# A change to a kernel

A Trainium2 kernel in Tile. Each change is traced through the code before it is run; then its result is given, and at the end why.

## The inputs

From the reference program:

~~~python
D_MODEL = 1024
BATCH = 1
SEQ = 1024
DEPTH = 2
DEC_BATCH = 1
DEC_SEQ = 1024
PAST_LEN = 128
GRID_W = 64
HEAD_DIM = 64
N_MIXERS = 4
GROUP_W = D_MODEL // N_MIXERS
N_HEADS_G = GROUP_W // HEAD_DIM
N_KV = 2
REP = N_HEADS_G // N_KV
KV_W = N_KV * HEAD_DIM
D_MIX = N_MIXERS * GROUP_W
RWKV_DECAY_RANK = 64
RWKV_A_RANK = 64
RWKV_SHIFT_W = 3 * GROUP_W + RWKV_DECAY_RANK + RWKV_A_RANK
LRU_C = 8.0
LRU_BLOCKS = 4
LRU_BLK = GROUP_W // LRU_BLOCKS
CONV_W = 4
CONV_LEFT = 2
Q_BLOCK = 128
WINDOW = 128
ROPE_THETA = 10000.0
NORM_EPS = 1e-6
GN_EPS = 64e-5
NEG = -1e30
A_W = RWKV_SHIFT_W + GROUP_W
B_W = GROUP_W + 2 * KV_W + GROUP_W
C_W = 2 * GROUP_W
D_W = GROUP_W + 2 * KV_W + GROUP_W
D_IN = A_W + B_W + C_W + D_W
kernel_name = "hybrid_bidir_parallel_heads_encoder"
_drawn_inputs = setup_inputs
def setup_inputs(seed: int = 0) -> dict:
    key = jax.random.key(seed)
    ks = jax.random.split(key, 24)
    L, G = DEPTH, GROUP_W
    nrm = lambda k, s: jax.random.normal(k, s, jnp.float32)
    a_target = jax.random.uniform(ks[20], (L, 2, G), jnp.float32, 0.9, 0.999)
    a_base = a_target ** (1.0 / LRU_C)
    lam = jnp.log(a_base) - jnp.log1p(-a_base)
    return {
        "x_prompt": nrm(ks[0], (BATCH, SEQ, D_MODEL)),
        "x_sample": nrm(ks[1], (DEC_BATCH, DEC_SEQ, D_MODEL)),
        "norm_g": 1.0 + 0.02 * nrm(ks[2], (L, D_MODEL)),
        "w_in": nrm(ks[3], (L, D_MODEL, D_IN)) * D_MODEL ** -0.5,
        "w_out": nrm(ks[4], (L, D_MIX, D_MODEL)) * D_MIX ** -0.5,
        "rwkv_shift": jax.random.uniform(ks[5], (L, 2, RWKV_SHIFT_W), jnp.float32, 0.0, 0.5),
        "rwkv_w0": jax.random.uniform(ks[6], (L, 2, G), jnp.float32, -6.0, 1.0),
        "rwkv_w_up": 0.1 * nrm(ks[7], (L, 2, RWKV_DECAY_RANK, G)),
        "rwkv_a0": 0.5 * nrm(ks[8], (L, 2, G)),
        "rwkv_a_up": 0.5 * RWKV_A_RANK ** -0.5 * nrm(ks[9], (L, 2, RWKV_A_RANK, G)),
        "rwkv_k_k": 0.85 + 0.02 * nrm(ks[10], (L, G)),
        "rwkv_k_a": 1.0 + 0.02 * nrm(ks[11], (L, G)),
        "rwkv_r_k": 0.1 * nrm(ks[12], (L, N_HEADS_G, HEAD_DIM)),
        "rwkv_ln_g": 1.0 + 0.02 * nrm(ks[13], (L, G)),
        "rwkv_ln_b": 0.02 * nrm(ks[14], (L, G)),
        "attn_q_norm": 1.0 + 0.02 * nrm(ks[15], (L, HEAD_DIM)),
        "attn_k_norm": 1.0 + 0.02 * nrm(ks[16], (L, HEAD_DIM)),
        "lru_conv_w": CONV_W ** -0.5 * nrm(ks[17], (L, CONV_W, G)),
        "lru_conv_b": 0.02 * nrm(ks[18], (L, G)),
        "lru_gate_w": LRU_BLK ** -0.5 * nrm(ks[19], (L, 2, 2, LRU_BLOCKS, LRU_BLK, LRU_BLK)),
        "lru_gate_b": 0.02 * nrm(ks[21], (L, 2, 2, G)),
        "lru_lambda": lam,
        "swa_sink": nrm(ks[22], (L, N_HEADS_G)),
        "final_g": 1.0 + 0.02 * nrm(ks[23], (D_MODEL,)),
    }
def setup_inputs(seed=0):
    import zlib
    import numpy as np
    out = dict(_drawn_inputs(seed))
    spreads = {}
    factors = {'rwkv_w_up': 3.346,
     'rwkv_k_k': 6.481,
     'rwkv_k_a': 5.482,
     'rwkv_ln_g': 7.083,
     'rwkv_ln_b': 6.307,
     'attn_q_norm': 8.0,
     'attn_k_norm': 8.0,
     'lru_gate_b': 26.206,
     'swa_sink': 6.403,
     'final_g': 8.435}
    for name, (base, spread) in spreads.items():
        noise = np.random.default_rng([zlib.crc32(name.encode()), seed]).standard_normal(out[name].shape)
        drawn = base * np.exp(spread * noise) if base else spread * noise
        out[name] = __import__('jax').numpy.asarray(drawn.astype(out[name].dtype))
    for name, factor in factors.items():
        out[name] = (out[name] * factor).astype(out[name].dtype)
    return out
~~~

## The kernel

This version passes the check below. Parts that the changes do not touch are left out, as marked.

~~~python
import math
from contextlib import ExitStack
import concourse.bass as bass
import concourse.tile as tile
from concourse import mybir
from concourse._compat import with_exitstack
F32 = mybir.dt.float32
F32R = mybir.dt.float32r
I32 = mybir.dt.int32
AF = mybir.ActivationFunctionType
ALU = mybir.AluOpType
AX = mybir.AxisListType
PSUM = bass.MemoryType.PSUM
DRAM = bass.MemoryType.DRAM
T = 1024
D = 1024
DEPTH = 2
ND = D // 128
NT = T // 128
CH = 64
NCH = T // CH
HT = T // 2
HC = NCH // 2
A_OFF, B_OFF, C_OFF, D_OFF = 0, 1152, 1920, 2432
ZA, ZB, ZD, ZC, ZN = 0, 7, 11, 15, 17
SC = -0.5 * math.exp(-0.5)
KEXP = 0.5 * CH * math.exp(-0.5)
LN2 = math.log(2.0)
R_NORM, R_SH0, R_SH1, R_W0, R_A0, R_KK, R_KA, R_RK = 0, 8, 15, 22, 26, 30, 32, 34
R_LNG, R_LNB, R_CW, R_CB, R_GB, R_LAM, R_ALL = 36, 38, 40, 48, 50, 58, 62
X_C0, X_HW0, X_HA0, X_KA2, X_RK, X_HGB, X_LA, X_NLA, X_ALL = 0, 7, 11, 15, 17, 19, 27, 31, 35
BUFS = {"halo": 2, "tp": 7, "ar": 4, "y": 2, "e": 7, "h": 16, "oh": 16}
class Trunk:
    def __init__(self, ctx, tc, w):
        self.tc, self.nc, self.w = tc, tc.nc, w
        pool = lambda name, bufs, **kw: ctx.enter_context(tc.tile_pool(name=name, bufs=bufs, **kw))
        self.const = pool("const", 1)
        self.par = pool("par", 2)
        self.smp = pool("small", 2)
        self.wp = pool("w", 2)
        self.pjp = pool("pj", 2, space=PSUM)
        self.pxp = pool("px", 3, space=PSUM)
        self.pap = pool("pa", 3, space=PSUM)
        self.drp = pool("dr", 1, space=DRAM)
        self.n = 0
    def nm(self, s):
        self.n += 1
        return f"{s}_{self.n}"
    def t(self, pool, tag, shape=(128, HT), dt=F32, **kw):
        if tag in BUFS:
            kw["bufs"] = BUFS[tag]
        return pool.tile(list(shape), dt, tag=tag, name=self.nm(tag), **kw)
    def small(self, s, shape, dt=F32):
        return self.t(self.smp, s, shape, dt)
    def px(self, shape=(128, 512)):
        return self.t(self.pxp, "px", shape)
    def pa(self, shape=(128, 512)):
        return self.t(self.pap, "pa", shape)
    def pj(self, shape=(128, 512)):
        return self.t(self.pjp, "pj", shape)
    def load(self, out, src):
        self.nc.sync.dma_start(out=out, in_=src)
    def mm(self, out, lhsT, rhs, start=True, stop=True, skip=False):
        if skip:
            self.nc.tensor.matmul(out=out, lhsT=lhsT, rhs=rhs, start=start, stop=stop, skip_group_check=True)
        else:
            self.nc.tensor.matmul(out=out, lhsT=lhsT, rhs=rhs, start=start, stop=stop)
    def load_consts(self):
        nc, w, c = self.nc, self.w, self.const
        self.ident = c.tile([128, 128], F32, name="ident")
        self.load(self.ident, w["c_ident"])
        self.identr = c.tile([128, 128], F32R, name="identr")
        nc.vector.tensor_copy(out=self.identr, in_=self.ident)
        self.ident2 = c.tile([128, CH], F32, name="ident2")
        self.load(self.ident2[0:64], w["c_ident"][0:64, 0:64])
        self.load(self.ident2[64:128], w["c_ident"][0:64, 0:64])
        self.bb = c.tile([128, 128], F32, name="bb")
        self.load(self.bb, w["c_bb"])
        self.bones = c.tile([128, 2], F32, name="bones")
        self.load(self.bones, w["c_bones"])
        self.ones = c.tile([128, 64], F32, name="ones")
        nc.vector.memset(self.ones, 1.0)
        self.onesr = c.tile([128, 128], F32R, name="onesr")
        nc.vector.tensor_copy(out=self.onesr, in_=self.ones[:, 0:1].to_broadcast([128, 128]))
        self.gmask = c.tile([128, 2, 2, CH], F32, name="gmask")
        self.load(self.gmask, w["c_gmask"])
        self.rst = [c.tile([128, NT], F32, name=f"rst{s}") for s in range(2)]
        self.smask = c.tile([128, HT], F32, name="smask")
        nc.vector.memset(self.smask, 1.0)
        nc.vector.memset(self.smask.rearrange("p (c t) -> p c t", t=CH)[:, :, 0:1], 0.0)
        self.cb = c.tile([128, 4], F32, name="cb")
# ... lines 92 to 94 left out
    def load_layer(self, l):
        nc, w = self.nc, self.w
        L = {"l": l}
        rows = self.t(self.par, "rows", (R_ALL, 128))
        def put(r, src):
            self.load(rows[r:r + src.shape[0], :], src)
        v1 = lambda a: a.rearrange("(k p) -> k p", p=128)
# ... lines 102 to 116 left out
        pt = self.px((128, R_ALL))
# ... lines 118 to 139 left out
        v.reciprocal(out=sp[:, 3], in_=sp[:, 3])
# ... lines 141 to 158 left out
        return L
    def rsqrt(self, x, shape, tag):
        v = self.nc.vector
        y = self.small(tag + "y", shape)
        t = self.small(tag + "t", shape)
        v.tensor_scalar(out=t.bitcast(I32), in0=x.bitcast(I32), scalar1=1, scalar2=None, op0=ALU.logical_shift_right)
        v.tensor_scalar(out=y.bitcast(I32), in0=t.bitcast(I32), scalar1=-1, scalar2=0x5F3759DF, op0=ALU.mult,
                        op1=ALU.add)
        for _ in range(3):
            v.scalar_tensor_tensor(out=t, in0=y, scalar=-0.5, in1=y, op0=ALU.mult, op1=ALU.mult)
            v.tensor_tensor(out=t, in0=t, in1=x, op=ALU.mult)
            v.scalar_tensor_tensor(out=y, in0=t, scalar=1.5, in1=y, op0=ALU.add, op1=ALU.mult)
        return y
    def rms_stat(self, acc, st):
        nc = self.nc
        pst = self.px((128, NT))
        for i in range(NT):
            self.mm(pst[:, i:i + 1], acc[:, 128 * i:128 * i + 128], self.ones[:, 0:1])
        ms = self.small("ms", (128, NT))
        nc.vector.tensor_scalar(out=ms, in0=pst, scalar1=1.0 / D, scalar2=1e-6, op0=ALU.mult, op1=ALU.add)
        r = self.rsqrt(ms, (128, NT), "rms")
        nc.vector.tensor_copy(out=st, in_=r)
    def add_sq(self, pool, acc, x, first):
        nc = self.nc
        if first:
            nc.scalar.activation(out=acc, in_=x, func=AF.Square)
        else:
            sq = self.t(pool, "sq")
            nc.scalar.activation(out=sq, in_=x, func=AF.Square)
            nc.gpsimd.tensor_tensor(out=acc, in0=sq, in1=acc, op=ALU.add)
    def split(self, src, hi, lo):
        self.nc.scalar.copy(out=hi, in_=src)
        self.nc.vector.tensor_tensor(out=lo, in0=src, in1=hi.bitcast(F32), op=ALU.subtract)
    def load_x_first(self, x, xdram, st):
        nc = self.nc
        with self.tc.tile_pool(name=self.nm("xf"), bufs=2) as pool:
# ... lines 195 to 216 left out
        for half in range(2):
# ... lines 218 to 236 left out
    def proj(self, wsrc, c0, h, cb):
        nc = self.nc
        ps = [self.pj() for _ in range(2)]
# ... lines 240 to 253 left out
        for half in range(2):
            cb(half, ps[half])
    def proj_store(self, pool, wsrc, c0, h, dst):
        def cb(half, p):
            m = self.t(pool, "m2")
            self.nc.scalar.copy(out=m, in_=p)
            self.load(dst[:, HT * half:HT * half + HT], m)
        self.proj(wsrc, c0, h, cb)
    def proj_gate(self, pool, wsrc, c0, h, dst):
        def cb(half, p):
            m = self.t(pool, "m2")
            self.nc.scalar.activation(out=m, in_=p, func=AF.Tanh, scale=0.5)
            self.nc.vector.scalar_tensor_tensor(out=m, in0=m, scalar=1.0, in1=p, op0=ALU.add, op1=ALU.mult)
            self.load(dst[:, HT * half:HT * half + HT], m)
        self.proj(wsrc, c0, h, cb)
    def a_load(self, pool, zd, blk, hf, L, tag):
# ... lines 270 to 282 left out
        return o
    def tok(self, dst, src):
        p = self.pa((128, HC, CH))
        for j in range(HC):
            for hs in (slice(0, 64), slice(64, 128)):
                self.mm(p[hs, j], src(j)[hs], self.ident[hs, hs])
        self.nc.scalar.copy(out=dst, in_=p)
    def a_stage(self, pool, zd, bd, p, hf, L, S):
        nc, par, x = self.nc, L["par"], L["x"]
        col = lambda t, i: t[:, i:i + 1]
        H = [slice(0, 64), slice(64, 128)]
# ... lines 294 to 300 left out
        sq = self.t(pool, "tp")
# ... lines 302 to 309 left out
        nc.scalar.copy(out=ex, in_=rs.unsqueeze(3).to_broadcast([128, 4, 2, 64]))
# ... lines 311 to 316 left out
        P = {"vt": vt, "k": k, "r": r, "kk": kk}
# ... lines 318 to 331 left out
    def a_prep_dir(self, pool, p, d, k, r, wa, kk, L, P):
# ... lines 333 to 336 left out
        H = [slice(0, 64), slice(64, 128)]
        tp = lambda: self.t(pool, "tp")
        th, tau = tp(), tp()
        for (b0, dst, bias) in ((0, th, X_HW0), (64, tau, X_HA0)):
# ... lines 341 to 357 left out
        ar = self.t(pool, "ar", (128, HC, 3, CH))
# ... lines 359 to 400 left out
    def a_inverse(self, pool, P):
# ... lines 402 to 404 left out
        NL = [P["nl", 0], P["nl", 1]]
# ... lines 406 to 409 left out
        sq = lambda t: t.rearrange("p n t -> p (n t)")[0:64, 0:1024].rearrange("p (s t) -> p s t", t=32)
# ... lines 411 to 413 left out
        nc.scalar.copy(out=m[0:32], in_=n0[0:32])
# ... lines 415 to 432 left out
        B = [(slice(64 * h, 64 * h + 32), slice(64 * h + 32, 64 * h + 64)) for h in range(2)]
        px = self.pa((128, HC, 32))
# ... lines 435 to 440 left out
        po = self.pa((128, HC, 32))
# ... lines 442 to 451 left out
    def a_post(self, pool, P, hf, S):
        nc = self.nc
        H = [slice(0, 64), slice(64, 128)]
        for d in range(2):
# ... lines 456 to 458 left out
            for g in range(2):
                xq = xs[:, 512 * g:512 * g + 512].rearrange("p (n x t) -> p n x t", x=2, t=CH)
                na, kt = P["na", d, g], P["kt", d, g]
                pf = self.pa((128, 4, 2, CH))
                for j in range(4):
                    for hs in H:
                        self.mm(pf[hs, j], nl[hs, 4 * g + j, 0], na[hs, j])
                nc.scalar.copy(out=xq, in_=pf)
                for (i, dst) in ((0, kt), (1, ar[:, 4 * g:4 * g + 4, 1:3])):
                    pw = self.pa((128, 4, 2, CH))
                    for j in range(4):
                        for hs in H:
                            self.mm(pw[hs, j], xq[hs, j, i], nl[hs, 4 * g + j, 1:3])
                    fl = lambda t: t.rearrange("p n x t -> p n (x t)")
                    nc.vector.tensor_tensor(out=fl(dst), in0=fl(dst), in1=fl(pw), op=ALU.subtract)
        vt = P["vt"]
        for d in range(2):
            pz = self.pa((128, HC, CH))
            for c in range(HC):
                for hs in H:
                    self.mm(pz[hs, c], P["kt", d, c // 4][hs, c % 4, 1], vt[hs, c])
            for g in range(2):
                c0 = HC * hf + 4 * g
                if d == 0:
                    nc.scalar.copy(out=S["z"][c0 // 4][:, :, 0], in_=pz[:, 4 * g:4 * g + 4])
                else:
                    nc.scalar.copy(out=S["z"][(12 - c0) // 4][:, ::-1, 1], in_=pz[:, 4 * g:4 * g + 4])
        py = self.pa((128, HC, CH))
        for d in range(2):
            for c in range(HC):
                for hs in H:
                    self.mm(py[hs, c], P["kt", d, c // 4][hs, c % 4, 0], vt[hs, c], start=d == 0 and c == 0,
                            stop=d == 1, skip=True)
        y = self.t(pool, "y", (128, HC, CH))
        nc.scalar.copy(out=y, in_=py)
        S["y", hf] = y
    def a_steps(self, S):
        nc = self.nc
        H = [slice(0, 64), slice(64, 128)]
        z = lambda i: S["z"][i // 4][:, i % 4]
        am = lambda d, c: S["am", d, c // HC][:, c % HC]
        for i in range(1, NCH - 1):
            zp = self.pa((128, 2, CH))
            for d in range(2):
                c = NCH - 1 - i if d else i
                for hs in H:
                    self.mm(zp[hs, d], am(d, c)[hs, 2], z(i - 1)[hs, d])
            nc.vector.tensor_tensor(out=z(i), in0=z(i), in1=zp, op=ALU.add)
        for hf in range(2):
            py = self.pa((128, HC, CH))
            first = True
            for j in range(HC):
                c = HC * hf + j
                for d, i in ((0, c - 1), (1, NCH - 2 - c)):
                    if i >= 0:
                        for hs in H:
                            self.mm(py[hs, j], am(d, c)[hs, 1], z(i)[hs, d], start=first, stop=True, skip=True)
                        first = False
            y = S["y", hf]
            nc.vector.tensor_tensor(out=y, in0=y, in1=py, op=ALU.add)
    def a_out(self, pool, S, p, L, bd, od):
        nc, par = self.nc, L["par"]
        b3 = lambda t: t.unsqueeze(2).to_broadcast([128, HC, CH])
        for hf in range(2):
            y = S["y", hf]
            mu = self.small("mu", (128, HC))
            nc.vector.tensor_reduce(out=mu, in_=y, axis=AX.X, op=ALU.add)
            nc.vector.tensor_scalar(out=mu, in0=mu, scalar1=1.0 / CH, scalar2=None, op0=ALU.mult)
            nc.vector.tensor_tensor(out=y, in0=y, in1=b3(mu), op=ALU.subtract)
            sq = self.t(pool, "tp", (128, HC, CH))
            nc.scalar.activation(out=sq, in_=y, func=AF.Square)
            va = self.small("va", (128, HC))
            nc.vector.tensor_reduce(out=va, in_=sq, axis=AX.X, op=ALU.add)
            nc.vector.tensor_scalar(out=va, in0=va, scalar1=1.0 / CH, scalar2=64e-5, op0=ALU.mult, op1=ALU.add)
            rs = self.rsqrt(va, (128, HC), "gn")
            nc.vector.tensor_tensor(out=y, in0=y, in1=b3(rs), op=ALU.mult)
            pt = self.pa((128, HC, CH))
            for j in range(HC):
                for hs in (slice(0, 64), slice(64, 128)):
                    self.mm(pt[hs, j], y[hs, j], self.ident[hs, hs])
            o = sq.rearrange("p c t -> p (c t)")
            nc.scalar.activation(out=o, in_=pt.rearrange("p c t -> p (c t)"), func=AF.Identity,
                                 scale=par[:, R_LNG + p:R_LNG + p + 1], bias=par[:, R_LNB + p:R_LNB + p + 1])
            yf = y.rearrange("p c t -> p (c t)")
            self.load(yf, bd[hf])
            nc.gpsimd.tensor_tensor(out=o, in0=o, in1=yf, op=ALU.add)
            self.load(od[:, HT * hf:HT * hf + HT], o)
    def mixer_a(self, zd, L, od):
        with self.tc.tile_pool(name=self.nm("a"), bufs=1) as pool:
# ... lines 548 to 550 left out
            L = dict(L, up=up)
            for p in range(2):
                S = {"z": [self.t(pool, f"z{q}", (128, 4, 2, CH)) for q in range(4)]}
                bd = [self.t(self.drp, "bd", (128, HT), bufs=4) for _ in range(2)]
                for hf in range(2):
                    self.a_stage(pool, zd, bd[hf], p, hf, L, S)
                self.a_steps(S)
                self.a_out(pool, S, p, L, bd, od[p])
    def mixer_c(self, zd, L, od):
        nc, par, x = self.nc, L["par"], L["x"]
        col = lambda t, i: t[:, i:i + 1]
        with self.tc.tile_pool(name=self.nm("c"), bufs=1) as pool:
            big = lambda tag, bufs=1: self.t(pool, tag, (128, T), bufs=bufs)
            gw = self.t(pool, "gw", (128, 4, 2, 128))
            nc.gpsimd.memset(gw, 0.0)
            for q in range(2):
                self.load(gw[64 * q:64 * q + 64, :, :, 64 * q:64 * q + 64],
# ... lines 568 to 610 left out
    def rope_table(self, pool, L, i):
        nc = self.nc
        rope = self.t(pool, "b", (128, 2, NT, 64))
        self.load(rope, self.w["c_rope"])
        rt = self.t(pool, "b", (128, 2, NT, 64))
        g = L["gn"][:, i]
        nc.vector.tensor_tensor(out=rt[:, 0], in0=rope[:, 0], in1=g.unsqueeze(1).to_broadcast([128, NT, 64]),
                                op=ALU.mult)
        gs = g.rearrange("p (h two k) -> p h two k", two=2, k=16)
        o = rt[:, 1].rearrange("p n (h two k) -> p n h two k", two=2, k=16)
        r = rope[:, 1].rearrange("p n (h two k) -> p n h two k", two=2, k=16)
        for a in range(2):
            nc.vector.tensor_tensor(out=o[:, :, :, a, :], in0=r[:, :, :, a, :],
                                    in1=gs[:, :, 1 - a, :].unsqueeze(1).to_broadcast([128, NT, 2, 16]), op=ALU.mult)
        return rt
    def head_norm_rope(self, pool, x, nt, nh, t0, rt):
        nc = self.nc
        n = nt * nh
        f = x.rearrange("p n h j -> p (n h) j")
        sq = self.t(pool, "b", (128, n, 64))
        nc.scalar.activation(out=sq, in_=f, func=AF.Square)
        ss = self.small("hss", (128, n))
        nc.vector.tensor_reduce(out=ss, in_=sq, axis=AX.X, op=ALU.add)
        nc.vector.tensor_scalar(out=ss, in0=ss, scalar1=1.0 / 64, scalar2=1e-6, op0=ALU.mult, op1=ALU.add)
        rs = self.rsqrt(ss, (128, n), "hn")
        nc.vector.tensor_tensor(out=f, in0=f, in1=rs.unsqueeze(2).to_broadcast([128, n, 64]), op=ALU.mult)
        t2 = sq.rearrange("p (n h) (b two k) -> p n h b two k", h=nh, two=2, k=16)
        xs = x.rearrange("p n h (b two k) -> p n h b two k", two=2, k=16)
        sn = rt[:, 1, t0:t0 + nt].rearrange("p n (b two k) -> p n b two k", two=2, k=16)
        for hh in range(nh):
            for a in range(2):
                nc.gpsimd.tensor_tensor(out=t2[:, :, hh, :, a, :], in0=xs[:, :, hh, :, 1 - a, :],
                                        in1=sn[:, :, :, a, :], op=ALU.mult)
        nc.vector.tensor_tensor(out=x, in0=x, in1=rt[:, 0, t0:t0 + nt].unsqueeze(2).to_broadcast([128, nt, nh, 64]),
                                op=ALU.mult)
        nc.vector.tensor_tensor(out=f, in0=f, in1=sq, op=ALU.add)
    def to_tokens(self, raws, dst, n, ps):
        nc = self.nc
        w = 128 * len(raws)
        for i0 in range(0, NT, n):
            p = ps()
            for j in range(n):
                for b, raw in enumerate(raws):
                    nc.tensor.transpose(out=p[:, w * j + 128 * b:w * j + 128 * b + 128],
                                        in_=raw[:, 128 * (i0 + j):128 * (i0 + j) + 128], identity=self.ident)
            nc.scalar.copy(out=dst(i0), in_=p[:, 0:w * n])
    def diag(self, out, x):
        n = x.shape[1]
        self.nc.gpsimd.tensor_tensor(out=out, in0=self.ident.unsqueeze(1).to_broadcast([128, n, 128]),
                                     in1=x.unsqueeze(2).to_broadcast([128, n, 128]), op=ALU.mult)
    def put_max(self, pool, mr, qb, ps):
        for r in range(2):
            for half in range(2):
                dg = self.t(pool, "e", (128, 4, 128), F32R)
                self.diag(dg, mr[:, r, 4 * half:4 * half + 4].bitcast(F32))
                p = ps()
                self.mm(p, self.onesr, dg.rearrange("p n q -> p (n q)"))
                self.nc.scalar.mul(out=qb[r][64:65, HT * half:HT * half + HT], in_=p[64:65], mul=-1.0)
    def finish_head_pair(self, pool, po, pd, out):
        nc = self.nc
        rec = self.t(pool, "e")
        nc.vector.reciprocal(out=rec, in_=pd)
        t = self.t(pool, "e")
        nc.vector.tensor_tensor(out=t, in0=rec, in1=po, op=ALU.mult)
        self.load(out, t)
    def mixer_bd(self, zd, L, od):
        with self.tc.tile_pool(name=self.nm("b"), bufs=15) as pool:
            self.mixer_b(pool, zd, L, od[2:4])
            self.mixer_d(pool, zd, L, od[6:8])
    def mixer_b(self, pool, zd, L, od):
        raws = []
        for i in range(4):
            r = self.t(pool, "b", (128, T))
            self.load(r, zd[ZB + i])
            raws.append(r)
        q = [self.t(pool, "b", (128, 4, 4, 64)) for _ in range(2)]
        k, v = self.t(pool, "b", (128, NT, 2, 64)), self.t(pool, "b", (128, NT, 2, 64))
        flat = lambda t: t.rearrange("p n h j -> p (n h j)")
        self.to_tokens(raws[0:2], lambda i: flat(q[i // 4][:, i % 4:i % 4 + 2]), 2, self.px)
        self.to_tokens(raws[2:3], lambda i: flat(k[:, i:i + 4]), 4, self.px)
        self.to_tokens(raws[3:4], lambda i: flat(v[:, i:i + 4]), 4, self.px)
        rt = self.rope_table(pool, L, 0)
        for i in range(2):
            self.head_norm_rope(pool, q[i], 4, 4, 4 * i, rt)
        self.head_norm_rope(pool, k, NT, 2, 0, self.rope_table(pool, L, 1))
        for g in range(2):
            self.attn_b(pool, q, k, v, g, od)
    def stack_b(self, pool, q, k, g):
        nc = self.nc
        qa = [self.t(pool, "b", (128, T), F32R) for _ in range(2)]
        qb = [self.t(pool, "b", (128, T), F32R) for _ in range(2)]
        ka, kb = self.t(pool, "b", (128, T), F32R), self.t(pool, "b", (128, T), F32R)
        nc.gpsimd.memset(kb[64:65].bitcast(F32), 1.0)
        for half in range(2):
            s = slice(HT * half, HT * half + HT)
            qd = [self.t(pool, "e", (128, 4, 128)) for _ in range(2)]
            for r in range(2):
                nc.vector.tensor_copy(out=qd[r].rearrange("p n (u j) -> p n u j", u=2),
                                      in_=q[half][:, :, 2 * g + r].unsqueeze(2).to_broadcast([128, 4, 2, 64]))
            kd = self.t(pool, "e", (128, 4, 128))
            nc.vector.tensor_copy(out=kd.rearrange("p n (u j) -> p n u j", u=2),
                                  in_=k[:, 4 * half:4 * half + 4, g].unsqueeze(2).to_broadcast([128, 4, 2, 64]))
            for r in range(2):
                p = self.px()
                for j in range(4):
                    nc.tensor.transpose(out=p[:, 128 * j:128 * j + 128], in_=qd[r][:, j], identity=self.ident)
                nc.scalar.copy(out=qa[r][:, s], in_=p)
                nc.vector.tensor_tensor(out=qb[r][0:64, s], in0=p[0:64], in1=qa[r][0:64, s].bitcast(F32),
                                        op=ALU.subtract)
            p = self.px()
            for j in range(4):
                nc.tensor.transpose(out=p[:, 128 * j:128 * j + 128], in_=kd[:, j], identity=self.ident)
            nc.scalar.copy(out=ka[:, s], in_=p)
            nc.scalar.copy(out=kb[0:64, s], in_=p[0:64])
            nc.vector.tensor_tensor(out=ka[64:128, s], in0=p[64:128], in1=ka[64:128, s].bitcast(F32),
                                    op=ALU.subtract)
        return qa, qb, ka, kb
    def attn_b(self, pool, q, k, v, g, od):
        nc = self.nc
        qa, qb, ka, kb = self.stack_b(pool, q, k, g)
        mx = self.small("mxb", (128, 2, NT, 2))
        for r in range(2):
            for i in range(NT):
                for half in range(2):
                    p = self.px()
                    self.mm(p, qa[r][:, 128 * i:128 * i + 128], ka[:, 512 * half:512 * half + 512])
                    nc.vector.tensor_reduce(out=mx[:, r, i, half:half + 1], in_=p, axis=AX.X, op=ALU.max)
        mr = self.small("mrb", (128, 2, NT), F32R)
        nc.vector.tensor_tensor(out=mr, in0=mx[:, :, :, 0], in1=mx[:, :, :, 1], op=ALU.max)
        self.put_max(pool, mr, qb, self.px)
        for half in range(2):
            s = slice(512 * half, 512 * half + 512)
            po = self.pj()
            acc = [[None, None], [None, None]]
            for kt in range(NT):
                ks = slice(128 * kt, 128 * kt + 128)
                for r in range(2):
                    p = self.px()
                    self.mm(p, ka[:, ks], qa[r][:, s], stop=False)
                    self.mm(p, kb[0:65, ks], qb[r][0:65, s], start=False)
                    e = self.t(pool, "e")
                    nc.scalar.activation(out=e, in_=p, func=AF.Exp)
                    self.mm(po[64 * r:64 * r + 64], v[:, kt, g, :], e, start=kt == 0, stop=kt == NT - 1)
                    u = kt % 2
                    if acc[r][u] is None:
                        acc[r][u] = e
                    else:
                        (nc.gpsimd if u else nc.vector).tensor_tensor(out=acc[r][u], in0=e, in1=acc[r][u],
                                                                      op=ALU.add)
            pd = self.px()
            for u in range(2):
                for r in range(2):
                    self.mm(pd[64 * r:64 * r + 64], self.ones, acc[r][u], start=u == 0, stop=u == 1)
            self.finish_head_pair(pool, po, pd, od[g][:, s])
    def mixer_d(self, pool, zd, L, od):
        b = lambda dt=F32, shape=(128, T): self.t(pool, "b", shape, dt)
        vr = b()
        self.load(vr, zd[ZD + 3])
        v = b(shape=(128, NT, 2, 64))
        self.to_tokens([vr], lambda i: v[:, i:i + 4].rearrange("p n h j -> p (n h j)"), 4, self.px)
        for g in range(2):
            self.attn_d(b, pool, zd, v, g, L, od)
    def attn_d(self, b, pool, zd, v, g, L, od):
        nc = self.nc
        al = b(shape=(128, 2, 3 * 128))
        self.load(al, self.w["c_alibi"][:, 2 * g:2 * g + 2, :])
        alibi = b(F32R, (128, 2, 3 * 128))
        nc.gpsimd.tensor_copy(out=alibi, in_=al)
        def twice(src):
            t = b()
            for i in range(2):
                self.load(t[64 * i:64 * i + 64], src)
            return t
        kr = twice(zd[ZD + 2][64 * g:64 * g + 64])
        ka, kb = b(F32R), b(F32R)
        nc.gpsimd.memset(kb[64:65].bitcast(F32), 1.0)
        nc.scalar.copy(out=ka, in_=kr)
        nc.scalar.copy(out=kb[0:64], in_=kr[0:64])
        nc.vector.tensor_tensor(out=ka[64:128], in0=kr[64:128], in1=ka[64:128].bitcast(F32), op=ALU.subtract)
        qa, qb = [], []
        for r in range(2):
# ... lines 792 to 794 left out
            nc.vector.scalar_tensor_tensor(out=c[0:64], in0=qr[0:64], scalar=0.125, in1=a[0:64].bitcast(F32),
                                           op0=ALU.mult, op1=ALU.subtract)
            qa.append(a)
            qb.append(c)
        mx = self.small("mxd", (128, 2, NT))
        for r in range(2):
            for i in range(NT):
                lo, hi = max(i - 1, 0), min(i + 2, NT)
                n = 128 * (hi - lo)
                p = self.px()
                self.mm(p[:, :n], qa[r][:, 128 * i:128 * i + 128], ka[:, 128 * lo:128 * hi], stop=False)
                b0 = 128 * (lo - i + 1)
                self.mm(p[:, :n], self.identr, alibi[:, r, b0:b0 + n], start=False)
                nc.vector.tensor_reduce(out=mx[:, r, i:i + 1], in_=p[:, :n], axis=AX.X, op=ALU.max)
        sk = L["sink"][:, 2 * g:2 * g + 2].unsqueeze(2).to_broadcast([128, 2, NT])
        mr = self.small("mrd", (128, 2, NT), F32R)
        nc.vector.tensor_tensor(out=mr, in0=mx, in1=sk, op=ALU.max)
        es = self.small("es", (128, 2, NT))
        nc.vector.tensor_tensor(out=es, in0=sk, in1=mr.bitcast(F32), op=ALU.subtract)
        nc.scalar.activation(out=es, in_=es, func=AF.Exp)
        self.put_max(pool, mr, qb, self.px)
        acc = []
        for r in range(2):
            a = b()
            self.diag(a.rearrange("p (n q) -> p n q", q=128), es[:, r])
            acc.append(a)
        for half in range(2):
            s = slice(HT * half, HT * half + HT)
            po = self.pj()
            first = [True, True]
            k0, k1 = (0, NT // 2 + 1) if half == 0 else (NT // 2 - 1, NT)
            for kt in range(k0, k1):
                lo, hi = max(kt - 1, 4 * half), min(kt + 2, 4 * half + 4)
                n = 128 * (hi - lo)
                ks = slice(128 * kt, 128 * kt + 128)
                qs = slice(128 * lo, 128 * hi)
                b0 = 128 * (lo - kt + 1)
                for r in range(2):
                    p = self.px()
                    self.mm(p[:, :n], ka[:, ks], qa[r][:, qs], stop=False)
                    self.mm(p[:, :n], kb[0:65, ks], qb[r][0:65, qs], start=False, stop=False)
                    self.mm(p[:, :n], self.identr, alibi[:, r, b0:b0 + n], start=False)
                    e = self.t(pool, "e")
                    nc.scalar.activation(out=e[:, :n], in_=p[:, :n], func=AF.Exp)
                    o0 = 128 * lo - HT * half
                    self.mm(po[64 * r:64 * r + 64, o0:o0 + n], v[:, kt, g, :], e[:, :n], start=first[r],
                            stop=kt == k1 - 1, skip=True)
                    first[r] = False
                    nc.gpsimd.tensor_tensor(out=acc[r][:, qs], in0=e[:, :n], in1=acc[r][:, qs], op=ALU.add)
            pd = self.px()
            for r in range(2):
                self.mm(pd[64 * r:64 * r + 64], self.ones, acc[r][:, s])
            self.finish_head_pair(pool, po, pd, od[g][:, s])
    def out_proj(self, l, od, gd, xdram, st):
        nc = self.nc
        with self.tc.tile_pool(name=self.nm("o"), bufs=3) as pool:
            oh = []
            for d in range(ND):
                hi, lo = [self.t(pool, "oh", (128, T), F32R) for _ in range(2)]
                for half in range(2):
                    s = slice(HT * half, HT * half + HT)
                    t, g = self.t(pool, "m2"), self.t(pool, "m2")
                    self.load(t, od[d][:, s])
                    self.load(g, gd[d][:, s])
                    nc.vector.scalar_tensor_tensor(out=t, in0=t, scalar=0.5, in1=g, op0=ALU.mult, op1=ALU.mult)
                    self.split(t, hi[:, s], lo[:, s])
                oh.append((hi, lo))
            acc = self.t(pool, "acc", (128, T), bufs=1)
            for b in range(ND):
                def cb(half, p, b=b):
                    s = slice(HT * half, HT * half + HT)
                    xo = self.t(pool, "m2")
                    self.load(xo, xdram[b, :, s])
                    nc.vector.tensor_tensor(out=xo, in0=xo, in1=p, op=ALU.add)
                    self.load(xdram[b, :, s], xo)
                    if b == 0:
                        nc.scalar.activation(out=acc[:, s], in_=xo, func=AF.Square)
                    else:
                        nc.scalar.activation(out=xo, in_=xo, func=AF.Square)
                        nc.gpsimd.tensor_tensor(out=acc[:, s], in0=xo, in1=acc[:, s], op=ALU.add)
                self.proj(self.w["w_out"][l], 128 * b, oh, cb)
            self.rms_stat(acc, st)
    def final(self, xdram, st, y):
        nc = self.nc
        with self.tc.tile_pool(name=self.nm("f"), bufs=4) as pool:
            g = self.t(pool, "fg", (128, D), bufs=1)
            self.load(g, self.w["final_g"].rearrange("(o c) -> o c", o=1).to_broadcast([128, D]))
            for q in range(2):
                xs = []
                for j in range(4):
                    t = self.t(pool, "xf", (128, T), bufs=8)
                    self.load(t, xdram[4 * q + j])
                    xs.append(t)
                for i in range(NT):
                    p = self.px()
# ... lines 890 to 897 left out
def trunk_kernel(ctx: ExitStack, tc: tile.TileContext, w, xs, ys):
    k = Trunk(ctx, tc, w)
    k.load_consts()
    xd = [k.drp.tile([ND, 128, T], F32, tag=f"xd{s}", name=f"xd{s}") for s in range(2)]
    prev = None
    def finish(u):
        l, s, od, gd = u
        k.out_proj(l, od, gd, xd[s], k.rst[s])
        if l == DEPTH - 1:
            k.final(xd[s], k.rst[s], ys[s])
    for l in range(DEPTH):
        L = k.load_layer(l)
        for s in range(2):
# ... lines 911 to 916 left out
            with tc.tile_pool(name=k.nm("h"), bufs=5) as pool:
# ... lines 918 to 938 left out
_INS = ["x_prompt", "x_sample", "norm_g", "w_in", "w_out", "rwkv_shift", "rwkv_w0", "rwkv_w_up", "rwkv_a0",
        "rwkv_a_up", "rwkv_k_k", "rwkv_k_a", "rwkv_r_k", "rwkv_ln_g", "rwkv_ln_b", "attn_q_norm", "attn_k_norm",
        "lru_conv_w", "lru_conv_b", "lru_gate_w", "lru_gate_b", "lru_lambda", "swa_sink", "final_g"]
_OUTS = [((1, 1024, 1024), "float32"), ((1, 1024, 1024), "float32")]
# ... lines 943 to 968 left out
def kernel(**inputs):
# ... lines 970 to 974 left out
    for name, a in list((n, inputs[n]) for n in _INS) + list(_constants().items()):
        a = _np.ascontiguousarray(a)
        arrays[f"in_{name}_dram"] = a
        w[name] = nc.dram_tensor(f"in_{name}_dram", a.shape, mybir.dt.from_np(a.dtype), kind="ExternalInput").ap()
    outs = []
    for i, (shape, dtype) in enumerate(_OUTS):
        outs.append(nc.dram_tensor(f"out_{i}_dram", shape, mybir.dt.from_np(_np.dtype(dtype)), kind="ExternalOutput").ap())
# ... lines 982 to 986 left out
~~~

## The check

Each version is built for the chip and then run in the instruction-level simulator with its race detector on. The run must end, and the outputs must be finite and agree with the reference within bounds. A version can fail by a data race, a semaphore race, a deadlock, NaN or inf, wrong values, a read of memory that it has not written, or a refusal by the build. The simulator fills memory that was never written with NaN and refuses most reads of bytes that still belong to an earlier tile. Tile gives a tile its slot at its first write; tiles of one tag take their slots in the order in which the code first writes them, while other ready work may be reordered; a deadlock over slots is found when the kernel is built. The race detector takes semaphore waits and drains, with what follows from them, as order. Queue order serves between TensorE's matmuls and transposes, except in the row-tile case below; on another engine it does not order a compute instruction's write after an earlier compute instruction's read, whatever the distance. It also counts as data races, when nothing orders them, two engines on one PSUM bank and 32-partition quadrant, reads included; two matmuls from different row tiles of one tiling mode into one bank and quadrant; and two Pool instructions in which different Q7 cores both read or both write the same 16 partitions, the cores being counted from each operand's start partition. A wait on an engine's compute instruction covers its earlier compute instructions. Most reads of SBUF or PSUM bytes last written under another tensor's name are refused, padding included.

## Change 1, to the kernel above

~~~diff
--- before.py
+++ after.py
@@ -29,7 +29,7 @@
 R_NORM, R_SH0, R_SH1, R_W0, R_A0, R_KK, R_KA, R_RK = 0, 8, 15, 22, 26, 30, 32, 34
 R_LNG, R_LNB, R_CW, R_CB, R_GB, R_LAM, R_ALL = 36, 38, 40, 48, 50, 58, 62
 X_C0, X_HW0, X_HA0, X_KA2, X_RK, X_HGB, X_LA, X_NLA, X_ALL = 0, 7, 11, 15, 17, 19, 27, 31, 35
-BUFS = {"halo": 2, "tp": 7, "ar": 4, "y": 2, "e": 7, "h": 16, "oh": 16}
+BUFS = {"halo": 2, "tp": 5, "ao": 1, "ar": 4, "y": 2, "e": 7, "h": 16, "oh": 16}
 class Trunk:
     def __init__(self, ctx, tc, w):
         self.tc, self.nc, self.w = tc, tc.nc, w
@@ -40,7 +40,8 @@
         self.wp = pool("w", 2)
         self.pjp = pool("pj", 2, space=PSUM)
         self.pxp = pool("px", 3, space=PSUM)
-        self.pap = pool("pa", 3, space=PSUM)
+        self.pap = pool("pa", 2, space=PSUM)
+        self.psp = pool("ps", 1, space=PSUM)
         self.drp = pool("dr", 1, space=DRAM)
         self.n = 0
     def nm(self, s):
@@ -56,6 +57,8 @@
         return self.t(self.pxp, "px", shape)
     def pa(self, shape=(128, 512)):
         return self.t(self.pap, "pa", shape)
+    def pss(self, shape=(128, 512)):
+        return self.t(self.psp, "ps", shape)
     def pj(self, shape=(128, 512)):
         return self.t(self.pjp, "pj", shape)
     def load(self, out, src):
@@ -498,14 +501,14 @@
         z = lambda i: S["z"][i // 4][:, i % 4]
         am = lambda d, c: S["am", d, c // HC][:, c % HC]
         for i in range(1, NCH - 1):
-            zp = self.pa((128, 2, CH))
+            zp = self.pss((128, 2, CH))
             for d in range(2):
                 c = NCH - 1 - i if d else i
                 for hs in H:
                     self.mm(zp[hs, d], am(d, c)[hs, 2], z(i - 1)[hs, d])
             nc.vector.tensor_tensor(out=z(i), in0=z(i), in1=zp, op=ALU.add)
         for hf in range(2):
-            py = self.pa((128, HC, CH))
+            py = self.pss((128, HC, CH))
             first = True
             for j in range(HC):
                 c = HC * hf + j
@@ -525,14 +528,14 @@
             nc.vector.tensor_reduce(out=mu, in_=y, axis=AX.X, op=ALU.add)
             nc.vector.tensor_scalar(out=mu, in0=mu, scalar1=1.0 / CH, scalar2=None, op0=ALU.mult)
             nc.vector.tensor_tensor(out=y, in0=y, in1=b3(mu), op=ALU.subtract)
-            sq = self.t(pool, "tp", (128, HC, CH))
+            sq = self.t(pool, "ao", (128, HC, CH))
             nc.scalar.activation(out=sq, in_=y, func=AF.Square)
             va = self.small("va", (128, HC))
             nc.vector.tensor_reduce(out=va, in_=sq, axis=AX.X, op=ALU.add)
             nc.vector.tensor_scalar(out=va, in0=va, scalar1=1.0 / CH, scalar2=64e-5, op0=ALU.mult, op1=ALU.add)
             rs = self.rsqrt(va, (128, HC), "gn")
             nc.vector.tensor_tensor(out=y, in0=y, in1=b3(rs), op=ALU.mult)
-            pt = self.pa((128, HC, CH))
+            pt = self.pss((128, HC, CH))
             for j in range(HC):
                 for hs in (slice(0, 64), slice(64, 128)):
                     self.mm(pt[hs, j], y[hs, j], self.ident[hs, hs])
@@ -653,7 +656,15 @@
                 for b, raw in enumerate(raws):
                     nc.tensor.transpose(out=p[:, w * j + 128 * b:w * j + 128 * b + 128],
                                         in_=raw[:, 128 * (i0 + j):128 * (i0 + j) + 128], identity=self.ident)
-            nc.scalar.copy(out=dst(i0), in_=p[:, 0:w * n])
+            d = dst(i0)
+            src = p[:, 0:w * n]
+            if len(d.shape) == 4:
+                src = src.rearrange("p (n h j) -> p n h j", n=n, j=64)
+            nc.scalar.copy(out=d, in_=src)
+    def values(self, pool):
+        v = self.t(pool, "v", (128, NT, 2, 65), bufs=1)
+        self.nc.gpsimd.memset(v[:, :, :, 64:65], 1.0)
+        return v
     def diag(self, out, x):
         n = x.shape[1]
         self.nc.gpsimd.tensor_tensor(out=out, in0=self.ident.unsqueeze(1).to_broadcast([128, n, 128]),
@@ -666,15 +677,28 @@
                 p = ps()
                 self.mm(p, self.onesr, dg.rearrange("p n q -> p (n q)"))
                 self.nc.scalar.mul(out=qb[r][64:65, HT * half:HT * half + HT], in_=p[64:65], mul=-1.0)
-    def finish_head_pair(self, pool, po, pd, out):
-        nc = self.nc
-        rec = self.t(pool, "e")
-        nc.vector.reciprocal(out=rec, in_=pd)
-        t = self.t(pool, "e")
-        nc.vector.tensor_tensor(out=t, in0=rec, in1=po, op=ALU.mult)
-        self.load(out, t)
+    def finish_head_pair(self, pool, po, es, out):
+        nc = self.nc
+        rec = self.small("rec", (128, 2, 4))
+        for r in range(2):
+            if es is None:
+                nc.vector.tensor_copy(out=rec[:, r], in_=po[r][:, :, 64])
+            else:
+                nc.vector.tensor_tensor(out=rec[:, r], in0=po[r][:, :, 64], in1=es[:, r], op=ALU.add)
+        nc.vector.reciprocal(out=rec, in_=rec)
+        t = self.t(pool, "e", (128, 4, 2, 64))
+        for r in range(2):
+            nc.vector.tensor_tensor(out=t[:, :, r], in0=po[r][:, :, 0:64],
+                                    in1=rec[:, r].unsqueeze(2).to_broadcast([128, 4, 64]), op=ALU.mult)
+        p = self.px()
+        for n in range(4):
+            nc.tensor.transpose(out=p[:, 128 * n:128 * n + 128], in_=t[:, n].rearrange("p r j -> p (r j)"),
+                                identity=self.ident)
+        o = self.t(pool, "e")
+        nc.scalar.copy(out=o, in_=p)
+        self.load(out, o)
     def mixer_bd(self, zd, L, od):
-        with self.tc.tile_pool(name=self.nm("b"), bufs=15) as pool:
+        with self.tc.tile_pool(name=self.nm("b"), bufs=13) as pool:
             self.mixer_b(pool, zd, L, od[2:4])
             self.mixer_d(pool, zd, L, od[6:8])
     def mixer_b(self, pool, zd, L, od):
@@ -684,11 +708,11 @@
             self.load(r, zd[ZB + i])
             raws.append(r)
         q = [self.t(pool, "b", (128, 4, 4, 64)) for _ in range(2)]
-        k, v = self.t(pool, "b", (128, NT, 2, 64)), self.t(pool, "b", (128, NT, 2, 64))
+        k, v = self.t(pool, "b", (128, NT, 2, 64)), self.values(pool)
         flat = lambda t: t.rearrange("p n h j -> p (n h j)")
         self.to_tokens(raws[0:2], lambda i: flat(q[i // 4][:, i % 4:i % 4 + 2]), 2, self.px)
         self.to_tokens(raws[2:3], lambda i: flat(k[:, i:i + 4]), 4, self.px)
-        self.to_tokens(raws[3:4], lambda i: flat(v[:, i:i + 4]), 4, self.px)
+        self.to_tokens(raws[3:4], lambda i: v[:, i:i + 4, :, 0:64], 4, self.px)
         rt = self.rope_table(pool, L, 0)
         for i in range(2):
             self.head_norm_rope(pool, q[i], 4, 4, 4 * i, rt)
@@ -728,20 +752,25 @@
     def attn_b(self, pool, q, k, v, g, od):
         nc = self.nc
         qa, qb, ka, kb = self.stack_b(pool, q, k, g)
-        mx = self.small("mxb", (128, 2, NT, 2))
+        mr = self.small("mrb", (128, 2, NT), F32R)
+        run = self.t(pool, "run", (128, HT + 2 * NT), bufs=1)
         for r in range(2):
             for i in range(NT):
+                ps = []
                 for half in range(2):
                     p = self.px()
                     self.mm(p, qa[r][:, 128 * i:128 * i + 128], ka[:, 512 * half:512 * half + 512])
-                    nc.vector.tensor_reduce(out=mx[:, r, i, half:half + 1], in_=p, axis=AX.X, op=ALU.max)
-        mr = self.small("mrb", (128, 2, NT), F32R)
-        nc.vector.tensor_tensor(out=mr, in0=mx[:, :, :, 0], in1=mx[:, :, :, 1], op=ALU.max)
+                    ps.append(p)
+                e = self.t(pool, "e")
+                nc.scalar.copy(out=e, in_=ps[0])
+                o = 2 * NT - 1 - NT * r - i
+                nc.vector.tensor_tensor_scan(out=run[:, o:o + HT], data0=ps[1], data1=e, initial=-3e38, op0=ALU.max,
+                                             op1=ALU.max)
+        nc.vector.tensor_copy(out=mr.rearrange("p r n -> p (r n)"), in_=run[:, HT - 1:HT - 1 + 2 * NT][:, ::-1])
         self.put_max(pool, mr, qb, self.px)
         for half in range(2):
             s = slice(512 * half, 512 * half + 512)
-            po = self.pj()
-            acc = [[None, None], [None, None]]
+            po = [self.pj((128, 4, 65)) for _ in range(2)]
             for kt in range(NT):
                 ks = slice(128 * kt, 128 * kt + 128)
                 for r in range(2):
@@ -750,24 +779,16 @@
                     self.mm(p, kb[0:65, ks], qb[r][0:65, s], start=False)
                     e = self.t(pool, "e")
                     nc.scalar.activation(out=e, in_=p, func=AF.Exp)
-                    self.mm(po[64 * r:64 * r + 64], v[:, kt, g, :], e, start=kt == 0, stop=kt == NT - 1)
-                    u = kt % 2
-                    if acc[r][u] is None:
-                        acc[r][u] = e
-                    else:
-                        (nc.gpsimd if u else nc.vector).tensor_tensor(out=acc[r][u], in0=e, in1=acc[r][u],
-                                                                      op=ALU.add)
-            pd = self.px()
-            for u in range(2):
-                for r in range(2):
-                    self.mm(pd[64 * r:64 * r + 64], self.ones, acc[r][u], start=u == 0, stop=u == 1)
-            self.finish_head_pair(pool, po, pd, od[g][:, s])
+                    for n in range(4):
+                        self.mm(po[r][:, n], e[:, 128 * n:128 * n + 128], v[:, kt, g, :], start=kt == 0 and n == 0,
+                                stop=kt == NT - 1, skip=True)
+            self.finish_head_pair(pool, po, None, od[g][:, s])
     def mixer_d(self, pool, zd, L, od):
         b = lambda dt=F32, shape=(128, T): self.t(pool, "b", shape, dt)
         vr = b()
         self.load(vr, zd[ZD + 3])
-        v = b(shape=(128, NT, 2, 64))
-        self.to_tokens([vr], lambda i: v[:, i:i + 4].rearrange("p n h j -> p (n h j)"), 4, self.px)
+        v = self.values(pool)
+        self.to_tokens([vr], lambda i: v[:, i:i + 4, :, 0:64], 4, self.px)
         for g in range(2):
             self.attn_d(b, pool, zd, v, g, L, od)
     def attn_d(self, b, pool, zd, v, g, L, od):
@@ -813,14 +834,9 @@
         nc.vector.tensor_tensor(out=es, in0=sk, in1=mr.bitcast(F32), op=ALU.subtract)
         nc.scalar.activation(out=es, in_=es, func=AF.Exp)
         self.put_max(pool, mr, qb, self.px)
-        acc = []
-        for r in range(2):
-            a = b()
-            self.diag(a.rearrange("p (n q) -> p n q", q=128), es[:, r])
-            acc.append(a)
         for half in range(2):
             s = slice(HT * half, HT * half + HT)
-            po = self.pj()
+            po = [self.pj((128, 4, 65)) for _ in range(2)]
             first = [True, True]
             k0, k1 = (0, NT // 2 + 1) if half == 0 else (NT // 2 - 1, NT)
             for kt in range(k0, k1):
@@ -836,15 +852,11 @@
                     self.mm(p[:, :n], self.identr, alibi[:, r, b0:b0 + n], start=False)
                     e = self.t(pool, "e")
                     nc.scalar.activation(out=e[:, :n], in_=p[:, :n], func=AF.Exp)
-                    o0 = 128 * lo - HT * half
-                    self.mm(po[64 * r:64 * r + 64, o0:o0 + n], v[:, kt, g, :], e[:, :n], start=first[r],
-                            stop=kt == k1 - 1, skip=True)
-                    first[r] = False
-                    nc.gpsimd.tensor_tensor(out=acc[r][:, qs], in0=e[:, :n], in1=acc[r][:, qs], op=ALU.add)
-            pd = self.px()
-            for r in range(2):
-                self.mm(pd[64 * r:64 * r + 64], self.ones, acc[r][:, s])
-            self.finish_head_pair(pool, po, pd, od[g][:, s])
+                    for i in range(lo, hi):
+                        self.mm(po[r][:, i - 4 * half], e[:, 128 * (i - lo):128 * (i - lo) + 128], v[:, kt, g, :],
+                                start=first[r], stop=kt == min(i + 1, NT - 1), skip=True)
+                        first[r] = False
+            self.finish_head_pair(pool, po, es[:, :, 4 * half:4 * half + 4], od[g][:, s])
     def out_proj(self, l, od, gd, xdram, st):
         nc = self.nc
         with self.tc.tile_pool(name=self.nm("o"), bufs=3) as pool:
~~~

### Trace

1. The hunks, in order.
- BUFS: "tp" 7 to 5; new tag "ao" with 1 slot.
- PSUM pools: "pa" 3 to 2, new "ps" 1; helper `pss`.
- `a_steps`: `zp`, `py` move to "ps". `a_out`: `sq` to "ao", `pt` to "ps".
- `to_tokens`: 4-D destination. `values`: tag "v", (128,8,2,65), column 64 set to 1 on Pool.
- `finish_head_pair`: token-major `po[r]`, small `rec`, transposes into a "px" tile, two "e" tiles.
- `mixer_bd`: "b" 15 to 13. `mixer_b`, `mixer_d`: `v` from `values`.
- `attn_b`: maximum by `tensor_tensor_scan` into "run"; `po` becomes two "pj" tiles (128,4,65); `acc`, `pd` removed.
- `attn_d`: same `po`; `acc` and its `diag` removed; `es` passed on.

2. PSUM banks: pj 2 + px 3 + pa 2 + ps 1 = 8, all eight banks, as before. `po[r]` is 4·65·4 = 1040 bytes, inside one bank; its slices start at 260·n bytes, multiples of 4.

3. Tag "ps" with one slot. `zp` for i=1 is read by `tensor_tensor(out=z(i), in0=z(i), in1=zp)`, which needs only z(0), z(1) and `am`; `zp` for i=2 follows it anyway. `py` hf=0 is freed by the add into `y`, then `py` hf=1, then `pt` hf=0, freed by the Identity activation. Each release depends on earlier work only. Can two row tiles now meet in a bank? `hs` gives rows 0:64 to output partitions 0:64 and rows 64:128 to 64:128, different quadrants within a tile; the next tile's first write waits on the previous tile's VectorE or ScalarE reader.

4. Tag "ao": `sq` hf=0 is written, reduced, rewritten as `o`, stored by `self.load(od[...], o)`; hf=1 takes the slot after that store. No cycle. 2 KiB is added and 4 KiB of "tp" is freed.

5. Tags "pa" (2) and "tp" (5). In the printed `a_post`, `pf`, `pw`, `pz`, `py` are each consumed before the next is needed; `tok` holds one. In `a_inverse`, `px` and `po` are two "pa" tiles. The lines that fix the peak live count of "tp" and "pa" in `a_stage`, `a_prep_dir`, `a_inverse` are left out, so a build deadlock there cannot be tested.

6. Tag "b" with 13 slots, `mixer_b`, in write order: raws 1–4, q 5–6, k 7, rope 8, rt 9, sq 10–11, rope 12, rt 13, sq 14. Tile 14 needs a freed slot, for example a raw's, freed after the transposes, whose results are copied to tiles 5–7 and `v`. `stack_b` g=0 adds six with q, q, k live: 9. For g=1 six more would give 15, but those of g=0 are released when g=0 ends, which needs nothing from g=1's "b" tiles; the shared "e" tiles follow code order. `attn_d` holds al, alibi, kr, ka, kb and about three per r: at most 11 printed or implied by name, lines 792–794 being left out. SBUF of the pool falls: two 4 KiB slots go, "v" adds 4160 bytes and "run" 2112.

7. `v`: Pool writes `v[:, :, :, 64:65]`, ScalarE writes `v[:, i:i+4, :, 0:64]` for i=0 and 4. With one raw, w=128, n=4, `src` of 512 columns splits into (4,2,64), matching. The q and k destinations are flat, 2-D, and skip the branch. All 65 columns are written before `v[:, kt, g, :]` is read. In `mixer_d` the new tile gets its own memset and copies; its single slot waits for the last `po` matmul of `attn_b` g=1, which precedes it in code. The Pool instructions after the memset in program order are not needed by `attn_b`.

8. The scan. Operands: `data0=ps[1]` in PSUM, `data1=e` in SBUF: one PSUM input, as the Trainium skill's page "PSUM — Partial Sum Buffer" requires of VectorE. ScalarE reads `ps[0]` in another bank. Two "px" tiles are live of three. With both ops max, the last element is the maximum over 1024 keys; -3e38 is finite in fp32. Offsets: r=0,i=0 gives o=15, writing 15..526; r=0,i=7 gives o=8, last 519; r=1,i=7 gives o=0, last 511. Does a later scan overwrite an earlier result? Each ends one column lower, so column o+511 survives. These writes overlap within one tile, so Tile orders them. The read `run[:, 511:527][:, ::-1]` gives index 0 = column 526 = (0,0) and index 15 = column 511 = (1,7), the `(r n)` order. Column 527 is never written and never read. For g=1 a new tile rewrites 0..526 after the copy releases the slot.

9. Accumulation in `attn_b`. `lhsT=e[:, 128n:128n+128]` is keys × queries, `rhs` is keys × 65, both F32; output is queries × 65. `start=kt == 0 and n == 0` clears the bank's bits on all four quadrants, since M=128. At kt=0, n=1..3 write disjoint columns 65..259 with bits clear and overwrite; kt=1..7 add. This is the first idiom on that same page. r=0 and r=1 are separate tiles, so separate banks. All are K=128, no row tiling. Both "pj" slots are live and both are released in `finish_head_pair` before half 1 writes.

10. Accumulation in `attn_d`, half 0: kt=0 has lo=0, hi=2 (i=0 with start, i=1); kt=1 i=0..2; kt=2 i=1..3; kt=3 i=2..3; kt=4 lo=3, hi=4, i=3. Each block gets keys i-1..i+1; first touches overwrite. Half 1: kt=3 gives i=4 with start; kt=7 lo=6, hi=8. Stops: i=3 at kt=4, i=7 at kt=7, all reached. All four slices are written in both halves.

11. Denominator. Column 64 is the sum of `e` over keys per query token. The old `diag` added `es[q]` once per query; now `es[:, r, 4·half:4·half+4]`, partition = token within block, shape (128,4), adds the same term to `po[r][:, :, 64]`. The largest term is near exp(0), so the reciprocal is finite. `rec` in place is an exact overlap on 8 elements. The removed `acc` chains carried only data edges that Tile drew for them; `e` is now freed by its matmuls into `po[r]`, four in `attn_b`.

12. Output layout. `t[:, n]` is tokens × (r j); transposed it is partition 64r+j, column 128n+token, the layout of the old `po` stored to `od[g][:, s]`. All of `t` and `p` is written. VectorE alone reads `po`; ScalarE alone reads `p`. "e" holds `t` and `o`, two of seven.

13. Weighing. No printed line gives a certain fault. The riskiest new access is the four groups sharing one bank in `po[r]`, closed by `start=kt == 0 and n == 0` and `first[r] = False`; next is the overlapping scan, closed by `o = 2 * NT - 1 - NT * r - i`. Open possibilities are a slot deadlock from "tp" 5 or "pa" 2 in omitted lines, and a build refusal of a new operand such as the 65-column matmul. The forecast is a pass, with real residual risk.

Verdict before the run: it passes the check (chance of passing: 62 in 100).

### Result

The version passed the check.

## Why change 1 passed

A near version read memory that it had not written, or went out of bounds:

~~~text
RuntimeError: Attempt to read data for sbuf tensor run_914_5884 (id: 593) accessed memory that's potentially conflicting with
  - h_77_410 (line 53, id: 69)
~~~

From that version to this one:

~~~diff
--- before.py
+++ after.py
@@ -767,5 +767,5 @@
                 nc.vector.tensor_tensor_scan(out=run[:, o:o + HT], data0=ps[1], data1=e, initial=-3e38, op0=ALU.max,
                                              op1=ALU.max)
-        nc.vector.tensor_copy(out=mr.rearrange("p r n -> p (r n)"), in_=run[:, HT:HT + 2 * NT][:, ::-1])
+        nc.vector.tensor_copy(out=mr.rearrange("p r n -> p (r n)"), in_=run[:, HT - 1:HT - 1 + 2 * NT][:, ::-1])
         self.put_max(pool, mr, qb, self.px)
         for half in range(2):
~~~

The most fragile place is the gather of the row maxima out of `run` in `attn_b`. The tile has `HT + 2 * NT` = 528 columns, 0..527. Each scan writes `run[:, o:o + HT]` with `o = 2 * NT - 1 - NT * r - i`, which runs from 15 down to 0, so the scans cover columns 0..526. Each scan's maximum sits in column o+511, and later scans end one column lower, so it survives. The passing read `run[:, HT - 1:HT - 1 + 2 * NT][:, ::-1]` takes columns 511..526, exactly those sixteen values, in `(r n)` order.

The near version read `run[:, HT:HT + 2 * NT]`, columns 512..527. Column 527 is inside the tile, but no scan writes it. The rule comes from the check as stated and from the message: most reads of SBUF or PSUM bytes last written under another tensor's name are refused, and this one was. The message names `run_914_5884` as the tensor read and `h_77_410` as the conflicting one, likely the earlier tile whose bytes still lay in column 527. By the indices, that read also shifts every maximum by one place and drops the one for r=1, i=7; its effect on the outputs was not run. The pass is a simulator result and does not settle behaviour on the chip.

The trace in hindsight. The forecast was right. Step 8 decided it: it recounted the offsets (15..526, last column 519, last column 511), matched the read 511..526 to `(r n)` order and noted that column 527 is neither written nor read. Step 13 ranked the shared-bank accumulation above the scan and cited the offset line rather than the read slice, where the near version broke. Step 5 and the `attn_d` count in step 6 rested on left-out lines. The pass settles, for the build and the simulator, the doubts over "tp" 5, "pa" 2, "b" 13 and the 65-column matmul.

To carry over. Where staggered writes leave their results in a padded scratch tile, list the columns written and the column of each result, then compare both ends of the gathering slice: a slice inside the tile's bounds can still reach a column that nothing wrote.
